# A change to a kernel

A Trainium2 kernel in raw Bass. Each change is traced through the code before it is run; then its result is given, and at the end why.

## The inputs

From the reference program:

~~~python
D_MODEL = 1024
BATCH = 1
SEQ = 256
DEPTH = 2
HEAD_DIM = 128
MOBA_HEADS = 4
RET_HEADS = 4
MOBA_BLOCK = 256
MOBA_TOPK = 3
MOBA_QCHUNK = 32
RET_CHUNK = 128
CONV_WIDTH = 3
PEER_HEADS = 8
PEER_NKEYS = 128
PEER_NEXPERTS = PEER_NKEYS * PEER_NKEYS
PEER_TOPK = 16
PEER_DKEY = 256
PEER_TOKCHUNK = 128
ROPE_THETA = 10000.0
EPS = 1e-6
N_EVEN = (DEPTH + 1) // 2
N_ODD = DEPTH // 2
MOBA_W = MOBA_HEADS * HEAD_DIM
RET_W = RET_HEADS * HEAD_DIM
EVEN_SPLITS = (MOBA_W, MOBA_W, MOBA_W, RET_W, RET_W, RET_W, RET_W)
EVEN_IN = sum(EVEN_SPLITS)
EVEN_OUT_IN = MOBA_W + RET_W
DEPTH_2 = 1
N_META = 16
BLOCK = 128
PAD_FRONT = BLOCK - N_META
HEAD_DIM_2 = 64
FOX_HEADS = 8
SWA_Q_HEADS = 8
SWA_KV_HEADS = 2
WINDOW = 128
N_BUCKETS = 32
MAX_DISTANCE = 128
D_FF = 2816
NEG = -1e30
FORGET_BIAS_INIT = 2.0
FOX_W = FOX_HEADS * HEAD_DIM_2
SWA_QW = SWA_Q_HEADS * HEAD_DIM_2
SWA_KVW = SWA_KV_HEADS * HEAD_DIM_2
D_IN = 3 * FOX_W + FOX_HEADS + SWA_QW + 2 * SWA_KVW + 2 * D_MODEL
def setup_inputs(seed=0):
    out = dict(first_inputs(seed))
    for name, value in second_inputs(seed + 1).items():
        if name != "x":
            out[name + "_2"] = value
    return out
def setup_inputs(seed=0):
    import zlib
    import numpy as np
    out = dict(_drawn_inputs(seed))
    spreads = {}
    factors = {'norm_ffn': 4.555,
     'forget_bias_2': 38.912,
     'fox_q_norm_2': 3.734,
     'fox_k_norm_2': 4.102,
     'swa_q_norm_2': 5.887,
     'swa_k_norm_2': 5.759,
     'swa_sinks_2': 8.0}
    for name, (base, spread) in spreads.items():
        noise = np.random.default_rng([zlib.crc32(name.encode()), seed]).standard_normal(out[name].shape)
        drawn = base * np.exp(spread * noise) if base else spread * noise
        out[name] = __import__('jax').numpy.asarray(drawn.astype(out[name].dtype))
    for name, factor in factors.items():
        out[name] = (out[name] * factor).astype(out[name].dtype)
    return out
~~~

## The kernel

This version passes the check below. Parts that the changes do not touch are left out, as marked.

~~~python
from contextlib import ExitStack
import numpy as np
import concourse.bass as bass
from concourse import mybir
ALU = mybir.AluOpType
ACT = mybir.ActivationFunctionType
AX = mybir.AxisListType
F32 = mybir.dt.float32
F32R = mybir.dt.float32r
F16 = mybir.dt.float16
U32 = mybir.dt.uint32
P = 128
D = 1024
K = D // P
S = 256
META = 16
TA = META + S
XS = slice(META, TA)
ALL = slice(0, TA)
NT = S // P
EPS = 1e-6
NEG = -1e30
HEADS = 4
RING = 4
# ... lines 25 to 27 left out
NKEYS = 128
PH = 8
TOPK = 16
GATE_SCALE = 2.0 ** 15
CANDS = 4 * TOPK + 4 * (TOPK - 4)
CHUNKS = NKEYS
FF = 2816
FC = FF // P
FOXH = 8
HD2 = 64
DX = 384
DM = 272
# ... lines 40 to 66 stand in the diff
    for u in range(units + lag + 1):
        if u < units:
            items.append(("score", u))
        if u > lag and (u - lag) % NT == 0:
            items.append(("mix", (u - lag) // NT - 1))
        if lag <= u < units + lag:
            items.append(("turn", u - lag))
# ... lines 74 to 79 left out
MIX_ITEMS = [("proj", 0), ("proj", 1), ("proj", 2), ("proj", 3), ("mean", 0), ("proj", 4), ("proj", 5), ("mean", 1), ("val", 0), ("lastval", 0), ("mean", 2),
             ("proj", 6), ("mean", 3), ("proj", 7), ("mean", 4), ("val", 1), ("lastval", 1), ("mean", 5), ("proj", 8), ("mean", 6), ("forget", 0),
# ... lines 82 to 101 left out
ITEMS_OF = {"up": 1, "upcoef": 3, "pair": 1, "down": 0}
SLOTS_OF = {"up": 1, "upcoef": 1, "pair": 2, "down": 1}
# ... lines 104 to 116 left out
W0 = {}
_n = 0
for _name, _count in STAGES:
    W0[_name] = _n
    _n += _count
def plan_slots():
    slots, base = [], {}
    def linear(name, items, kinds, array, first=0):
        base[name] = len(slots)
        n = first
        for i, (kind, j) in enumerate(items):
            if kind in kinds:
                last = items.index(("lastval", j)) if ("lastval", j) in items and kind == "val" else i
                for _ in range(2 if kind == "val" else 1):
                    slots.append((array, n, D, ("item", W0[name] + last)))
                    n += 1
# ... lines 133 to 149 left out
        for x, (kind, e, h, steps) in enumerate(SEGMENTS):
# ... lines 151 to 170 left out
SLOTS, SLOT0 = plan_slots()
# ... lines 172 to 175 left out
CONST = {}
# ... lines 177 to 180 left out
    CONST[_name] = (_n, _n + _count)
    _n += _count
N_CONST = _n
# ... lines 184 to 187 left out
        self.sem, self.n = sem, 0
    def up(self):
        self.n += 1
        return 1
def build(nc, a):
    with ExitStack() as ctx:
        def sb(name, shape, dt=F32):
            return ctx.enter_context(nc.sbuf_tensor(name, shape, dt))
        def sem(name):
            return ctx.enter_context(nc.semaphore(name))
        stream = sb("stream", [P, K, TA])
# ... lines 199 to 203 left out
        const = sb("const", [P, N_CONST])
        rstd = sb("rstd", [P, TA])
# ... lines 206 to 225 left out
        keys4 = sb("keys4", [P, NKEYS, 4], F16)
        small = sb("small", [P, 16])
        ranks = sb("ranks", [P, TOPK, 4], F16)
# ... lines 229 to 232 left out
        work = ctx.enter_context(nc.psum_tensor("work", [P, 4, 512], F32))
# ... lines 234 to 236 left out
        ident, iota = cst("ident"), cst("iota")
        gains = cst("gains").rearrange("p (n k) -> p n k", k=K)
        conv = cst("conv").rearrange("p (w k) -> p w k", k=K)
        eps_col, eps64_col, eps2_col = small[:, 0:1], small[:, 1:2], small[:, 5:6]
        gain45, root4 = lead_gain[:, 0, :], lead_gain[:, 1, :]
# ... lines 242 to 255 left out
        decay = early[:, 2 * S:].rearrange("p (h n) -> p h n", h=HEADS)
# ... lines 257 to 261 left out
        silu1 = view("even", [HEADS, S])
# ... lines 263 to 268 left out
        att1_hi, att1_lo = [view("even", [2 * HEADS, S], arena_parts) for _ in range(2)]
# ... lines 270 to 320 left out
        table = view("mix", [FOXH])
        onehot = view("mix", [DTAB])
        table_out = view("mix", [DTAB])
        sinks = view("mix", [FOXH])
# ... lines 325 to 332 stand in the diff
        chunk_ready, chunk_used = sem("chunk_ready"), sem("chunk_used")
        hi_ready, lo_ready = sem("hi_ready"), sem("lo_ready")
        squares_ready, plain_ready, lead_ready = sem("squares_ready"), sem("plain_ready"), sem("lead_ready")
        square_used, raw_lead, raw_ready = sem("square_used"), sem("raw_lead"), sem("raw_ready")
        coef_read, hots_used = sem("coef_read"), sem("hots_used")
        stream_block = sem("stream_block")
        normed_ready, stream_ready = sem("normed_ready"), sem("stream_ready")
# ... lines 340 to 346 stand in the diff
        mixed_ready = sem("mixed_ready")
        zy_ready = sem("zy_ready")
        gate_diff_ready, gate_exp_ready, picks_ready = sem("gate_diff_ready"), sem("gate_exp_ready"), sem("picks_ready")
        hots_ready, hots_read = sem("hots_ready"), sem("hots_read")
# ... lines 351 to 356 left out
        gains_ready, lead_hi, lead_lo, lead_square = sem("gains_ready"), sem("lead_hi"), sem("lead_lo"), sem("lead_square")
# ... lines 358 to 364 left out
        vec = Tally(sem("vec_step"))
        own = Tally(sem("act_step"))
        def done(w):
            return bank_done[w % 4], w // 4 + 1
        def freed(w):
            return bank_free[w % 4], w // 4 + 1
        def plain(n, k, cols):
            return gate_b[:, k, :] if n in (1, 3) else normed[:, k, cols]
        def even_bank(kind, j):
            return W0["even"] + EVEN_BANKS.index((kind, j))
        def wait_bank(pe, w):
            if w >= 4:
                pe.wait_ge(*freed(w - 4))
# ... lines 378 to 386 left out
        def split_hi(act, n, i=0, slots=4, step=1):
            if n >= RING:
                act.wait_ge(*used_by_pe(n - RING, i, step))
            act.wait_ge(landed[n % RING], i * (16 * slots // RING) + 16 * (n // RING + 1))
            width = SLOTS[n][2]
            act.activation(ring_hi[:, n % RING, 0:width], ring[:, n % RING, 0:width], ACT.Copy).then_inc(hi_ready, 1)
        def split_lo(eng, n, i=0, slots=4):
            eng.wait_ge(hi_ready, i * slots + (n + 1))
            width = SLOTS[n][2]
            eng.tensor_tensor(ring_lo[:, n % RING, 0:width], ring[:, n % RING, 0:width], ring_hi[:, n % RING, 0:width].bitcast(F32), ALU.subtract).then_inc(lo_ready, 1)
        def product3(pe, out, n, k, hi, lo, start, stop, **more):
            m = n % RING
            w_hi, w_lo = ring_hi[:, m, k * P:(k + 1) * P], ring_lo[:, m, k * P:(k + 1) * P]
            pe.matmul(out, w_hi, hi, start=start, stop=False, **more)
            pe.matmul(out, w_hi, lo, start=False, stop=False, **more)
            return pe.matmul(out, w_lo, hi, start=False, stop=stop, **more)
# ... lines 403 to 410 left out
        def _(sp):
            def load(n):
                src, width = source(n)
                if n >= RING:
                    sp.wait_ge(lo_ready, n - RING + 1)
                sp.dma_start(ring[:, n % RING, 0:width], src).then_inc(landed[n % RING], 16)
            def expert_loads(l):
                for x, (kind, e, h, steps) in enumerate(SEGMENTS):
                    base, per = SLOT0[f"expert{l}.{x}"], 4 * SLOTS_OF[kind]
                    for q in range(per):
                        load(base + q)
                    with sp.Fori(0, steps // 4 - 1) as i:
                        for q in range(per, 2 * per):
                            n = base + q
# ... lines 425 to 433 stand in the diff
            n = RING
            for l in range(2):
                while n < SLOT0[f"expert{l}.0"]:
                    load(n)
# ... lines 438 to 440 left out
            while n < len(SLOTS):
                load(n)
                n += 1
            sp.wait_ge(stream_ready, 7)
            sp.dma_start(a["out"], stream[:, :, XS]).then_inc(stored, 16)
            sp.wait_ge(stored, 16)
        @block.gpsimd
        def _(pool):
# ... lines 449 to 451 left out
            for x, slots in enumerate(POOL_SLOTS):
                if x % 3 == 0:
# ... lines 454 to 457 left out
                    pool.dma_start(desk[:, 0:16 * NKEYS], a[f"subkey{x // 3}"]).then_inc(keys_in, 16)
                pool.wait_ge(lo_ready, slots[0])
# ... lines 460 to 483 left out
        def _(pe):
            def norm(n, cols):
# ... lines 486 to 499 left out
            def project_two(w, n, cols, ready, count, hi=normed_hi, lo=normed_lo, then=lambda k: None):
# ... lines 501 to 503 left out
                pe.wait_ge(lo_ready, n + 2)
                for k in range(K):
                    pe.wait_ge(ready, count + k + 1)
                    for x in range(2):
                        mm = product3(pe, work[:, (w + x) % 4, 0:width], n + x, k, hi[:, k, cols], lo[:, k, cols], k == 0, k == K - 1)
                        if k == K - 1:
                            mm.then_inc(bank_done[(w + x) % 4], 1)
# ... lines 511 to 513 left out
            def values(w, n, slots, tiles):
                wait_bank(pe, w)
                pe.wait_ge(lo_ready, n + slots)
# ... lines 517 to 526 left out
                mm.then_inc(bank_done[w % 4], 1)
            def even():
                n = SLOT0["even"]
                for kind, j in EVEN_ITEMS:
                    w = even_bank(kind, j) if (kind, j) in EVEN_BANKS else None
                    bank = work[:, w % 4, :] if w is not None else None
                    h, t = j // NT, j % NT
                    if kind == "proj":
                        project(w, n, XS, ready=first_lo if j == 0 else None)
                        n += 1
                    elif kind == "gate":
                        project(w, n, XS)
                        n += 1
                    elif kind == "val":
# ... lines 541 to 546 stand in the diff
                        wait_bank(pe, w)
                        pe.wait_ge(first_rstd, 1)
                        for t in range(NT):
                            mm = pe.transpose(bank[:, t * P:(t + 1) * P], rstd[:, t * P:(t + 1) * P], ident)
                        mm.then_inc(bank_done[w % 4], 1)
                    elif kind == "score":
                        wait_bank(pe, w)
                        pe.wait_ge(turned_ready, EVEN_PROJ.index(HEADS + h) + 1)
                        pe.matmul(bank[:, 0:P * (t + 1)], qk1[:, h, t * P:(t + 1) * P], qk1[:, HEADS + h, 0:P * (t + 1)],
                                  start=True, stop=True).then_inc(bank_done[w % 4], 1)
                    elif kind == "turn":
                        wait_bank(pe, w)
                        pe.wait_ge(probs_ready, j + 1)
                        for b in range(t + 1):
                            mm = pe.transpose(bank[:, b * P:(b + 1) * P], scores1[:, j % 4, b * P:(b + 1) * P], ident)
                        mm.then_inc(bank_done[w % 4], 1)
                    elif kind == "mix":
                        wait_bank(pe, w)
                        for t in range(NT):
                            pe.wait_ge(*freed(even_bank("turn", NT * j + t)))
                        pe.wait_ge(*freed(even_bank("val", j // 2)))
                        pe.matmul(bank[:, 0:P], val1[:, j, 0, :], prob1[:, j % 2, 0, 0:P], start=True, stop=True)
                        pe.matmul(bank[:, P:S], val1[:, j, 0, :], prob1[:, j % 2, 0, P:S], start=True, stop=False)
                        pe.matmul(bank[:, P:S], val1[:, j, 1, :], prob1[:, j % 2, 1, P:S], start=False, stop=True).then_inc(bank_done[w % 4], 1)
                    elif kind == "inner":
                        wait_bank(pe, w)
                        pe.wait_ge(turned_ready, EVEN_PROJ.index(3 * HEADS + j) + 1)
                        q, k = qk1[:, 2 * HEADS + j, :], qk1[:, 3 * HEADS + j, :]
                        pe.matmul(bank[:, 0:S], k[:, 0:P], q[:, 0:S], start=True, stop=True)
                        pe.matmul(bank[:, S:S + P], k[:, P:S], q[:, P:S], start=True, stop=True).then_inc(bank_done[w % 4], 1)
                    elif kind == "outer":
                        wait_bank(pe, w)
                        pe.wait_ge(inner_ready, j + 1)
                        pe.wait_ge(*freed(even_bank("val", (HEADS + j) // 2)))
                        v = val1[:, HEADS + j, :, :]
                        pe.matmul(bank[:, 0:P], v[:, 0, :], inner1[:, j % 2, 0:P], start=True, stop=True)
                        pe.matmul(bank[:, P:S], v[:, 0, :], inner1[:, j % 2, P:S], start=True, stop=False)
                        pe.matmul(bank[:, P:S], v[:, 1, :], inner1[:, j % 2, S:S + P], start=False, stop=True).then_inc(bank_done[w % 4], 1)
                    elif kind == "mean":
# ... lines 586 to 591 stand in the diff
                    w = W0[name] + c
                    wait_bank(pe, w)
                    for y, k in enumerate([*first, *range(K, blocks)] if c == 0 else range(blocks)):
                        if k % K == 0:
                            pe.wait_ge(lo_ready, n + k // K + 1)
                        if c == 0:
                            pe.wait_ge(*ready(k))
                        mm = product3(pe, work[:, w % 4, 0:width], n + k // K, k % K, hi(k), lo(k), y == 0, y == blocks - 1)
                        if k % K == K - 1 and k < blocks - 1 and blocks > K:
                            mm.then_inc(part_used, 1)
                    mm.then_inc(bank_done[w % 4], 1)
                    n += -(-blocks // K)
            def peer(l):
                n = SLOT0[f"query{l}"]
                for i, (kind, j) in enumerate(QUERY_ITEMS):
# ... lines 607 to 613 left out
                    elif kind == "rstd":
# ... lines 615 to 618 left out
                        mm.then_inc(bank_done[w % 4], 1)
                    else:
                        t, g = j
                        wait_bank(pe, w)
                        pe.wait_ge(keys_in, 16 * (l + 1))
# ... lines 624 to 627 left out
                        mm.then_inc(bank_done[w % 4], 1)
                def up(n, w, i=0, slots=4, step=1, coef_item=None):
                    pe.wait_ge(bank_free[w % 4], i * step + w // 4)
                    pe.wait_ge(lo_ready, i * slots + (n + 1))
                    for k in range(K):
                        mm = product3(pe, work[:, w % 4, 0:S], n, k, normed_hi[:, k, XS], normed_lo[:, k, XS], k == 0, k == K - 1)
                        if coef_item is not None and k == K // 2 - 1:
                            coefficients(*coef_item, i)
                    mm.then_inc(bank_done[w % 4], 1)
# ... lines 637 to 659 left out
                for x, (kind, e, h, steps) in enumerate(SEGMENTS):
                    w0, base, per, step = W0[f"expert{l}.{x}"], SLOT0[f"expert{l}.{x}"], 4 * SLOTS_OF[kind], ITEMS_OF[kind]
# ... lines 662 to 683 left out
                    tail = 4 if x == 0 or e is not None and e + steps == CHUNKS else 0
# ... lines 685 to 732 left out
            def mix():
                w0, n = W0["mix"], SLOT0["mix"]
# ... lines 735 to 798 left out
            def attend():
                w0, n_before = W0["att"], HEADS * NT
                pe.wait_ge(qk2_ready, 8)
                pe.wait_ge(forget_lo, 1)
                for i, (kind, u) in enumerate(ATT_ITEMS):
# ... lines 804 to 806 left out
                    if kind == "score":
# ... lines 808 to 810 left out
                        half = slice((h % 2) * HD2, (h % 2 + 1) * HD2)
# ... lines 812 to 818 left out
                        mm.then_inc(bank_done[w % 4], 1)
                        half_gate(u // 16, u % 16)
                    elif kind == "turn":
# ... lines 822 to 826 left out
                        mm.then_inc(bank_done[w % 4], 1)
                    else:
# ... lines 829 to 832 left out
                        half = slice((h % 2) * HD2, (h % 2 + 1) * HD2)
                        for t in range(NT):
                            pe.wait_ge(*freed(w0 + ATT_ITEMS.index(("turn", NT * u + t))))
                        if u == 0:
                            pe.wait_ge(*freed(W0["mix"] + MIX_ITEMS.index(("swaval", 0))))
                        for b in range(NT + 1):
                            rows, t = min(P, TA - b * P), max(b - 1, 0)
                            v = val2[0:rows, h // 2, b, (h % 2) * HD2:(h % 2 + 1) * HD2] if fox else \
                                val2[0:rows, 4, b, (h // 4) * HD2:(h // 4 + 1) * HD2]
                            mm = pe.matmul(work[half, w % 4, t * P:S], v, prob2[0:rows, u % 2, b, t:NT, :].rearrange("p t q -> p (t q)"),
                                           start=(b == 0), stop=(b == NT), skip_group_check=True)
                        mm.then_inc(bank_done[w % 4], 1)
# ... lines 845 to 854 stand in the diff
            peer(1)
            feed_forward(1, ALL)
            mix()
            attend()
            branch()
            linear("mixout", lambda k: normed_hi[:, k, XS], lambda k: normed_lo[:, k, XS], S, lambda k: (branch_ready, k + 1))
            feed_forward(2, XS)
        @block.scalar
        def _(act):
# ... lines 864 to 868 left out
            def norm(n, cols, beside=lambda k: None):
# ... lines 870 to 874 left out
                act.wait_ge(*done(w))
                act.activation(rstd[:, 0:width], work[:, w % 4, 0:width], ACT.Sqrt, bias=eps_col).then_inc(bank_free[w % 4], 1)
# ... lines 877 to 883 left out
            def load_root():
                act.activation(small[:, 6:7], eps_col, ACT.Sqrt)
            def split_and_square(name, n, cols, widths=1):
                width = cols.stop - cols.start
                load_root()
                for c in range(K + 1):
                    if c < K:
                        split_to(SLOT0[name] + (c + 1) * widths - 1)
                    if c:
                        k = c - 1
                        act.wait_ge(*freed(W0[name] + k))
                        act.activation(raw_parts[n][0][:, k, :], stream[:, k, XS], ACT.Copy, scale=gains[:, n, k:k + 1]).then_inc(raw_lead, 1)
                        if k >= 3:
                            act.wait_ge(square_used, (K - 1) * SUMMED.index(n) + k - 2)
                        act.activation(square[:, k % 2, 0:width] if k else square_sum[:, 0:width], stream[:, k, cols], ACT.Square).then_inc(squares_ready, 1)
            def empty(w, dst, src, func=ACT.Copy):
# ... lines 900 to 913 stand in the diff
                n = SLOT0["even"]
                for kind, j in EVEN_ITEMS:
                    w = even_bank(kind, j) if (kind, j) in EVEN_BANKS else None
                    bank = work[:, w % 4, :] if w is not None else None
# ... lines 918 to 920 left out
                    if kind == "proj":
# ... lines 922 to 924 left out
                        act.wait_ge(*done(w))
                        act.activation(qk1raw[:, s % 4, :], bank[:, 0:S], ACT.Copy)
                        act.activation(qk1turn[0:HD2, s % 4, :], bank[HD2:P, 0:S], ACT.Copy, scale=-1.0)
                        act.activation(qk1turn[HD2:P, s % 4, :], bank[0:HD2, 0:S], ACT.Copy).then_inc(bank_free[w % 4], 1)
                    elif kind == "val":
                        act.wait_ge(*done(w))
                        act.wait_ge(*freed(even_bank("turnr", 0)))
                        act.activation(val1[:, 2 * j:2 * j + 2, 0, :], bank[:, 0:S].rearrange("p (h d) -> p h d", h=2), ACT.Copy, scale=small[:, 2:3])
                        act.activation(val1[:, 2 * j:2 * j + 2, 1, :], bank[:, S:2 * S].rearrange("p (h d) -> p h d", h=2), ACT.Copy, scale=small[:, 3:4]).then_inc(bank_free[w % 4], 1)
                    elif kind == "rstd":
                        act.wait_ge(first_done, 1)
                        act.activation(rstd[:, 0:S], acc[:, 0, 0:S], ACT.Sqrt, bias=eps_col).then_inc(first_root, 1)
                        act.wait_ge(gains_ready, 1)
                        act.activation(root4, root4, ACT.Sqrt, bias=eps_col).then_inc(own.sem, own.up())
                        act.wait_ge(own.sem, own.n)
                    elif kind == "turnr":
                        empty(w, small[:, 2:2 + NT], bank[:, 0:S].rearrange("p (t q) -> p t q", t=NT)[:, :, 0])
                    elif kind == "exp":
# ... lines 943 to 945 left out
                    elif kind == "turn":
                        h, t = j // NT, j % NT
                        if h >= 2:
                            act.wait_ge(*done(even_bank("mix", h - 2)))
                        empty(w, prob1[:, h % 2, 0:t + 1, t * P:(t + 1) * P], bank[:, 0:(t + 1) * P].rearrange("p (b q) -> p b q", q=P))
                    elif kind == "outer":
                        empty(w, ret1[:, j, :], bank[:, 0:S])
                        act.wait_ge(*freed(w))
                        act.activation(retsq[:, j, :], ret1[:, j, :], ACT.Square).then_inc(retsq_ready, 1)
# ... lines 955 to 962 stand in the diff
                    w = w0 + i
                    if kind == "score":
                        act.wait_ge(scores_ready, n_before + u + 1)
# ... lines 966 to 969 left out
                    elif kind == "turn":
                        turn_copy(w, u, i)
                        beside(u + 3)
            def peer(l):
# ... lines 974 to 1015 left out
                for x, (kind, e, h, steps) in enumerate(SEGMENTS):
# ... lines 1017 to 1022 left out
                    w0, base, slots, step = W0[f"expert{l}.{x}"], SLOT0[f"expert{l}.{x}"], SLOTS_OF[kind], ITEMS_OF[kind]
# ... lines 1024 to 1102 left out
            def mix():
                w0, n = W0["mix"], SLOT0["mix"]
# ... lines 1105 to 1157 left out
            def attend():
                w0 = W0["att"]
# ... lines 1160 to 1194 left out
        def _(dve):
# ... lines 1196 to 1207 left out
            def norm(n, cols, beside=lambda k: None):
# ... lines 1209 to 1214 left out
                dve.reciprocal(rstd[:, 0:width], rstd[:, 0:width]).then_inc(vec.sem, vec.up())
# ... lines 1216 to 1219 left out
                for k in range(K + 1):
                    beside(k)
                    if k < K:
                        dve.scalar_tensor_tensor(plain(n, k, cols), stream[:, k, cols], gains[:, n, k:k + 1], rstd[:, 0:width], ALU.mult, ALU.mult
                                                 ).then_inc(plain_ready, 1)
                    if k:
                        dve.wait_ge(lead_ready, first + k)
# ... lines 1227 to 1240 stand in the diff
                    step()
            def even():
                n = SLOT0["even"]
                for kind, j in EVEN_ITEMS:
                    w = even_bank(kind, j) if (kind, j) in EVEN_BANKS else None
# ... lines 1246 to 1248 left out
                    elif kind == "rstd":
                        dve.wait_ge(first_root, 1)
                        dve.reciprocal(rstd[:, 0:S], rstd[:, 0:S]).then_inc(first_rstd, 1)
                        dve.wait_ge(first_rstd, 1)
                        dve.wait_ge(early_in, 16)
                        for x in (cos, sin):
                            dve.tensor_tensor(x, x, rstd[:, 0:S], ALU.mult).then_inc(vec.sem, vec.up())
                        step()
                    elif kind == "rot":
                        s = EVEN_PROJ.index(j)
                        dve.wait_ge(*freed(even_bank("proj", j)))
                        dve.tensor_tensor(qk1[:, j, :], qk1raw[:, s % 4, :], cos, ALU.mult).then_inc(vec.sem, vec.up())
                        dve.tensor_tensor(rot_tmp[:, s % 2, :], qk1turn[:, s % 4, :], sin, ALU.mult).then_inc(vec.sem, vec.up())
                        step()
                        dve.tensor_tensor(qk1[:, j, :], qk1[:, j, :], rot_tmp[:, s % 2, :], ALU.add).then_inc(turned_ready, 1)
                    elif kind == "exp":
# ... lines 1265 to 1267 left out
                        if j >= 4:
                            dve.wait_ge(*done(even_bank("turn", j - 4)))
                        dve.wait_ge(*done(b))
                        dve.scalar_tensor_tensor(row, work[:, b % 4, 0:P * (t + 1)], P ** -0.5, cst("causal")[:, (1 - t) * P:S], ALU.mult, ALU.add).then_inc(bank_free[b % 4], 1)
# ... lines 1272 to 1275 left out
                    elif kind == "norm":
# ... lines 1277 to 1281 left out
                        dve.tensor_scalar(row, row, total, None, ALU.mult).then_inc(probs_ready, 1)
                    elif kind == "out":
                        b = even_bank("mix", j)
                        dve.wait_ge(*done(b))
                        dve.tensor_copy(att1_hi[:, j, :], work[:, b % 4, 0:S]).then_inc(vec.sem, vec.up())
                        step()
                        dve.tensor_tensor(att1_lo[:, j, :], work[:, b % 4, 0:S], att1_hi[:, j, :].bitcast(F32), ALU.subtract).then_inc(bank_free[b % 4], 1)
                    elif kind == "decay":
                        b = even_bank("inner", j)
                        dve.wait_ge(*done(b))
                        if j >= 2:
                            dve.wait_ge(*done(even_bank("outer", j - 2)))
                        dve.tensor_tensor(inner1[:, j % 2, :], work[:, b % 4, 0:384], decay[:, j, :], ALU.mult).then_inc(bank_free[b % 4], 1)
                        dve.wait_ge(*freed(b))
                        dve.engine_nop().then_inc(inner_ready, 1)
                    elif kind == "unit":
                        dve.wait_ge(*freed(even_bank("mean", j)))
                        dve.reciprocal(retms[:, j, :], retms[:, j, :]).then_inc(vec.sem, vec.up())
                        step()
# ... lines 1301 to 1308 stand in the diff
                        dve.tensor_tensor(ret1[:, j, :], ret1[:, j, :], silu1[:, j, :], ALU.mult).then_inc(vec.sem, vec.up())
                        step()
                        parts(HEADS + j, slice(0, S), ret1[:, j, :], mixed_ready, att1_hi, att1_lo)
            def soft_rows(items, name, scores, n_before, term, width_of, sink, out, beside=lambda u: None):
                w0 = W0[name]
                normalised = [0]
                def normalise_to(last):
                    while normalised[0] <= last:
# ... lines 1317 to 1322 left out
                        dve.tensor_scalar(row, row, total, None, ALU.mult).then_inc(probs_ready, 1)
                        normalised[0] += 1
                for i, (kind, u) in enumerate(items):
# ... lines 1326 to 1328 left out
                    if kind == "score":
                        normalise_to(u - 2)
                        if u >= 4:
                            dve.wait_ge(*done(w0 + items.index(("turn", u - 4))))
                        dve.wait_ge(*done(w))
                        dve.scalar_tensor_tensor(row, work[:, w % 4, 0:n], *term(u)).then_inc(bank_free[w % 4], 1)
# ... lines 1335 to 1394 left out
            def choose(l):
# ... lines 1396 to 1407 left out
                for t in range(NT):
# ... lines 1409 to 1458 left out
                    gate = chosen[:, t, 2, :].rearrange("p (k h) -> p h k", h=PH)
# ... lines 1460 to 1465 left out
            def peer(l):
# ... lines 1467 to 1513 left out
                for x, (kind, e, h, steps) in enumerate(SEGMENTS):
                    if x == 0:
                        continue
                    w0, base, slots, pace = W0[f"expert{l}.{x}"], SLOT0[f"expert{l}.{x}"], SLOTS_OF[kind], ITEMS_OF[kind]
# ... lines 1518 to 1607 left out
            def feed_forward(x, cols):
                width = cols.stop - cols.start
                for i, (kind, c) in enumerate(FFN_ITEMS):
                    split_to(SLOT0[f"ffn{x}"] + i)
                    w = W0[f"ffn{x}"] + i
                    if kind == "ffgate":
# ... lines 1614 to 1617 left out
                        elif 8 <= c <= 10:
                            half = 4 >> (c - 8)
# ... lines 1620 to 1645 left out
            def mix():
                w0, n = W0["mix"], SLOT0["mix"]
                dve.wait_ge(const2_in, 16 * 7)
                for i, (kind, j) in enumerate(MIX_ITEMS):
# ... lines 1650 to 1676 left out
                    elif kind == "table":
                        lo, hi = ((0, DX), (DX, DTAB))[j]
                        dve.wait_ge(*done(w))
                        dve.tensor_copy(table_out[0:FOXH, lo:hi], work[0:FOXH, w % 4, 0:hi - lo]).then_inc(bank_free[w % 4], 1)
                        dve.wait_ge(*freed(w))
                        dve.engine_nop().then_inc(table_ready, 1)
            def attend():
                def out(w, u):
                    x, h = u // FOXH, u % FOXH
                    half = slice((h % 2) * HD2, (h % 2 + 1) * HD2)
                    src = work[half, w % 4, 0:S]
                    dve.tensor_copy(att2_hi[half, x, h // 2, :], src).then_inc(vec.sem, vec.up())
                    step()
                    dve.tensor_tensor(att2_lo[half, x, h // 2, :], src, att2_hi[half, x, h // 2, :].bitcast(F32), ALU.subtract).then_inc(bank_free[w % 4], 1)
# ... lines 1691 to 1699 left out
                soft_rows(ATT_ITEMS, "att", scores2, HEADS * NT, term, lambda u: META + P * (u % NT + 1), lambda u: u >= FOXH * NT, out,
                          lambda u: split_to(SLOT0["gates"] + (u - 1) // 2))
            def branch():
                for c in range(K):
# ... lines 1704 to 1707 left out
                    for x in range(2):
                        dve.wait_ge(*done(w + x))
                        dve.tensor_tensor(mix_t[:, b, x, :], work[:, (w + x) % 4, 0:S], gate2[x][:, c, :], ALU.mult).then_inc(bank_free[(w + x) % 4], 1)
                    for x in range(2):
                        dve.wait_ge(*freed(w + x))
# ... lines 1713 to 1723 stand in the diff
            even()
            residual("evenout", 1, XS, squares=1)
            peer(0)
            odd()
# ... lines 1728 to 1731 left out
            norm(6, ALL, first_rows)
# ... lines 1733 to 1736 left out
            norm(7, XS)
            feed_forward(2, XS)
            residual("ffn2out", 7, XS, 0.5, 3)
def fixed_arrays():
    f = np.float32
    c = {"ident": np.eye(P, dtype=f), "inv_d": np.full((P, P), 1.0 / D, f), "inv_head": np.full((P, P), 1.0 / P, f)}
    half = P // 2
    c["inv_half"] = np.kron(np.eye(2), np.full((HD2, HD2), 1.0 / HD2)).astype(f)
    c["iota"] = np.tile(np.arange(P, dtype=f), (P, 1))
# ... lines 1746 to 1770 left out
def kernel(**inputs):
# ... lines 1772 to 1779 left out
    const, late = fixed_arrays()
    gains = [x["norm_mix"][0], x["norm_ffn"][0], x["norm_mix"][1], x["norm_ffn"][1], x["final_norm"],
# ... lines 1782 to 1828 left out
~~~

## The check

Each version is built for the chip and then run in the instruction-level simulator with its race detector on. The run must end, and the outputs must be finite and agree with the reference within bounds. A version can fail by a data race, a semaphore race, a deadlock, NaN or inf, wrong values, a read of memory that it has not written, or a refusal by the build. The simulator fills memory that was never written with NaN and refuses most reads of bytes that still belong to an earlier tile.

## Change 1, to the kernel above

~~~diff
--- before.py
+++ after.py
@@ -40,27 +40,32 @@
 DTAB = DX + DM
 NB = 32
 EVEN_ITEMS = [
-    ("proj", 0), ("proj", 4), ("sum", 0), ("proj", 1), ("rstd", 0), ("rot", 0), ("rot", 4), ("proj", 5), ("rot", 1), ("turnr", 0),
-    ("score", 0), ("proj", 2), ("exp", 0), ("rot", 5), ("norm", 0),
-    ("turn", 0), ("score", 1), ("proj", 6), ("exp", 1), ("rot", 2), ("norm", 1),
-    ("turn", 1), ("score", 2), ("val", 0), ("exp", 2), ("rot", 6), ("norm", 2),
-    ("mix", 0), ("turn", 2), ("score", 3), ("proj", 3), ("exp", 3), ("norm", 3), ("out", 0),
-    ("turn", 3), ("score", 4), ("proj", 7), ("exp", 4), ("rot", 3), ("norm", 4),
-    ("turn", 4), ("score", 5), ("val", 1), ("exp", 5), ("rot", 7), ("norm", 5),
-    ("mix", 1), ("turn", 5), ("score", 6), ("proj", 8), ("exp", 6), ("norm", 6), ("out", 1),
-    ("mix", 2), ("turn", 6), ("score", 7), ("proj", 12), ("exp", 7), ("rot", 8), ("norm", 7), ("out", 2),
-    ("turn", 7), ("val", 2), ("rot", 12),
-    ("mix", 3), ("inner", 0), ("proj", 9), ("decay", 0), ("out", 3),
-    ("outer", 0), ("proj", 13), ("rot", 9), ("proj", 10), ("rot", 13),
-    ("mean", 0), ("inner", 1), ("proj", 14), ("decay", 1), ("rot", 10), ("unit", 0),
-    ("outer", 1), ("proj", 11), ("rot", 14),
-    ("mean", 1), ("inner", 2), ("proj", 15), ("decay", 2), ("rot", 11), ("unit", 1), ("val", 3), ("rot", 15),
-    ("inner", 3), ("outer", 2), ("gate", 0), ("decay", 3), ("mean", 2), ("outer", 3), ("gate", 1), ("raw", 0), ("unit", 2),
-    ("mean", 3), ("gate", 2), ("raw", 1), ("silu", 0), ("silu", 1), ("tail", 0), ("unit", 3), ("tail", 1),
-    ("gate", 3), ("raw", 2), ("silu", 2), ("tail", 2), ("raw", 3), ("silu", 3), ("tail", 3)]
+    ("proj", 0), ("proj", 4), ("gate", 0), ("sum", 0), ("rstd", 0), ("proj", 8), ("rot", 0), ("rot", 4), ("proj", 12), ("turnr", 0),
+    ("score", 0), ("exp", 0), ("rot", 8), ("norm", 0), ("val", 0),
+    ("turn", 0), ("score", 1), ("exp", 1), ("rot", 12), ("norm", 1), ("proj", 1),
+    ("turn", 1), ("inner", 0), ("decay", 0), ("rot", 1), ("proj", 5),
+    ("mix", 0), ("out", 0), ("rot", 5), ("val", 2),
+    ("score", 2), ("exp", 2), ("outer", 0), ("norm", 2), ("proj", 9),
+    ("turn", 2), ("score", 3), ("exp", 3), ("rot", 9), ("norm", 3), ("proj", 13),
+    ("turn", 3), ("rot", 13), ("proj", 2),
+    ("mix", 1), ("out", 1), ("inner", 1), ("decay", 1), ("rot", 2), ("proj", 6),
+    ("outer", 1), ("rot", 6), ("proj", 10),
+    ("score", 4), ("exp", 4), ("rot", 10), ("norm", 4), ("val", 1),
+    ("turn", 4), ("score", 5), ("exp", 5), ("norm", 5), ("proj", 14),
+    ("turn", 5), ("mean", 0), ("mean", 1), ("unit", 0), ("rot", 14), ("proj", 11),
+    ("mix", 2), ("out", 2), ("inner", 2), ("decay", 2), ("unit", 1), ("rot", 11), ("val", 3),
+    ("outer", 2), ("proj", 15),
+    ("mean", 2), ("unit", 2), ("rot", 15), ("gate", 1),
+    ("inner", 3), ("decay", 3), ("raw", 0), ("raw", 1), ("silu", 0), ("silu", 1), ("proj", 3),
+    ("outer", 3), ("tail", 0), ("rot", 3), ("proj", 7),
+    ("mean", 3), ("unit", 3), ("tail", 1), ("rot", 7), ("gate", 2),
+    ("score", 6), ("exp", 6), ("score", 7), ("exp", 7), ("raw", 2), ("norm", 6), ("norm", 7), ("silu", 2), ("tail", 2), ("gate", 3),
+    ("turn", 6), ("turn", 7), ("raw", 3), ("silu", 3), ("mix", 3), ("out", 3), ("tail", 3)]
 EVEN_BANKS = [item for item in EVEN_ITEMS if item[0] in ("proj", "val", "gate", "turnr", "score", "turn", "mix", "inner", "outer", "mean")]
 EVEN_PROJ = [j for kind, j in EVEN_ITEMS if kind == "proj"]
 EVEN_SLOT = {"proj": lambda j: [j], "val": lambda j: [16 + 2 * j, 17 + 2 * j], "gate": lambda j: [24 + j]}
+EARLY_GATES = (0, 1)
+LATE_BLOCKS = (3, 7)
 EVEN_IN = [s for kind, j in EVEN_BANKS if kind in EVEN_SLOT for s in EVEN_SLOT[kind](j)]
 def attention_items(units, lag=3):
     items = []
@@ -325,8 +330,9 @@
         w_forget = view("mix", [K, FOXH])
         mix_y = view("after", [2, S])
         mix_t = view("after", [2, 2, S])
-        x_in, early_in, meta_in = sem("x_in"), sem("early_in"), sem("meta_in")
-        const_in, const2_in, keys_in = sem("const_in"), sem("const2_in"), sem("keys_in")
+        x_in = [sem("x_in0"), sem("x_in1")]
+        early_in, meta_in = sem("early_in"), sem("meta_in")
+        const_in, gains_in, const2_in, keys_in = sem("const_in"), sem("gains_in"), sem("const2_in"), sem("keys_in")
         landed = [sem(f"landed{r}") for r in range(RING)]
         bank_done = [sem(f"bank_done{b}") for b in range(4)]
         bank_free = [sem(f"bank_free{b}") for b in range(4)]
@@ -340,7 +346,7 @@
         turned_ready = sem("turned_ready")
         first_hi, first_lo, first_square = sem("first_hi"), sem("first_lo"), sem("first_square")
         first_sum, first_done, first_root, first_rstd = sem("first_sum"), sem("first_done"), sem("first_root"), sem("first_rstd")
-        silu1_ready = sem("silu1_ready")
+        raw1_ready, silu1_ready = sem("raw1_ready"), sem("silu1_ready")
         scores_ready, exp_ready, probs_ready = sem("scores_ready"), sem("exp_ready"), sem("probs_ready")
         inner_ready = sem("inner_ready")
         retsq_ready, retstd_ready = sem("retsq_ready"), sem("retstd_ready")
@@ -425,9 +431,14 @@
                             array, index, _, _ = SLOTS[n]
                             sp.wait_ge(lo_ready, i * per + (n - RING + 1))
                             sp.dma_start(ring[:, n % RING, :], a[array][i * 4 + index]).then_inc(landed[n % RING], 16)
-            sp.dma_start(const[:, :], a["const"]).then_inc(const_in, 16)
-            sp.dma_start(stream[:, :, XS], a["x"]).then_inc(x_in, 16)
-            for n in range(RING):
+            g0, g1 = CONST["gains"]
+            sp.dma_start(const[:, g0:g1], a["const"][:, g0:g1]).then_inc(gains_in, 16)
+            for x, half in enumerate((slice(0, K // 2), slice(K // 2, K))):
+                sp.dma_start(stream[:, half, XS], a["x"][:, half, :]).then_inc(x_in[x], 16)
+            load(0)
+            sp.dma_start(const[:, 0:g0], a["const"][:, 0:g0]).then_inc(const_in, 16)
+            sp.dma_start(const[:, g1:], a["const"][:, g1:]).then_inc(const_in, 16)
+            for n in range(1, RING):
                 load(n)
             sp.dma_start(early, a["early"]).then_inc(early_in, 16)
             sp.dma_start(stream[:, :, 0:META], a["meta"]).then_inc(meta_in, 16)
@@ -541,6 +552,7 @@
                         values(w, n, 2, [META, META + P])
                         n += 2
                     elif kind == "sum":
+                        pe.wait_ge(const_in, 32)
                         pe.wait_ge(first_sum, 1)
                         pe.matmul(acc[:, 0, 0:S], cst("inv_d"), squares[:, 0, XS], start=True, stop=True).then_inc(first_done, 1)
                     elif kind == "turnr":
@@ -586,6 +598,20 @@
                         wait_bank(pe, w)
                         pe.wait_ge(retsq_ready, j + 1)
                         pe.matmul(bank[:, 0:S], cst("inv_head"), retsq[:, j, :], start=True, stop=True).then_inc(bank_done[w % 4], 1)
+            def even_out():
+                n, w0 = SLOT0["evenout"], W0["evenout"]
+                soon = [k for k in range(K) if k not in LATE_BLOCKS]
+                order = [(c, k) for ks in (soon, LATE_BLOCKS) for c in range(2) for k in ks] + [(c, k) for c in range(2, K) for k in range(K)]
+                for c, k in order:
+                    w = w0 + c
+                    if k == 0:
+                        wait_bank(pe, w)
+                        pe.wait_ge(lo_ready, n + c + 1)
+                    if c == 0:
+                        pe.wait_ge(*(freed(even_bank("mix", k)) if k < HEADS else (mixed_ready, k - HEADS + 1)))
+                    mm = product3(pe, work[:, w % 4, 0:S], n + c, k, att1_hi[:, k, :], att1_lo[:, k, :], k == 0, k == K - 1)
+                    if k == K - 1:
+                        mm.then_inc(bank_done[w % 4], 1)
             def linear(name, hi, lo, width, ready, blocks=K, first=range(K)):
                 n = SLOT0[name]
                 for c in range(K):
@@ -845,10 +871,8 @@
             def branch():
                 for c, x in [(1, 0), (0, 1), (1, 1)] + [(c, x) for c in range(2, K) for x in range(2)]:
                     branch_item(c, x)
-            pe.wait_ge(const_in, 16)
             even()
-            linear("evenout", lambda k: att1_hi[:, k, :], lambda k: att1_lo[:, k, :], S,
-                   lambda k: freed(even_bank("mix", k)) if k < HEADS else (mixed_ready, k - HEADS + 1))
+            even_out()
             peer(0)
             odd()
             linear("oddout", lambda k: z2_hi[:, k, :], lambda k: z2_lo[:, k, :], S, lambda k: (zy_ready, k + 1))
@@ -900,14 +924,14 @@
                 act.wait_ge(*done(w))
                 act.activation(dst, src, func).then_inc(bank_free[w % 4], 1)
             def first_parts():
-                act.wait_ge(const_in, 16)
-                act.wait_ge(x_in, 16)
+                load_root()
+                act.wait_ge(gains_in, 16)
                 for k in range(K):
+                    act.wait_ge(x_in[2 * k // K], 16)
                     act.activation(normed_hi[:, k, XS], stream[:, k, XS], ACT.Copy, scale=gains[:, 0, k:k + 1]).then_inc(first_hi, 1)
                     if k == 3:
                         split_to(-2)
                 split_to(-1)
-                load_root()
                 for k in range(K):
                     act.activation(squares[:, k, XS], stream[:, k, XS], ACT.Square).then_inc(first_square, 1)
             def even():
@@ -955,8 +979,10 @@
                     elif kind == "mean":
                         act.wait_ge(*done(w))
                         act.activation(retms[:, j, :], bank[:, 0:S], ACT.Sqrt, bias=eps_col).then_inc(bank_free[w % 4], 1)
+                    elif kind == "gate" and j in EARLY_GATES:
+                        empty(w, silu1[:, j, :], bank[:, 0:S])
                     elif kind == "silu":
-                        act.wait_ge(*freed(even_bank("gate", j)))
+                        act.wait_ge(raw1_ready, j + 1)
                         act.activation(silu1[:, j, :], silu1[:, j, :], ACT.Silu).then_inc(silu1_ready, 1)
             def softmax(items, w0, name, scores, n_before, width_of, turn_copy, beside=lambda u: None):
                 for i, (kind, u) in enumerate(items):
@@ -1227,14 +1253,20 @@
                         dve.tensor_tensor(normed_lo[:, k - 1, cols], plain(n, k - 1, cols), normed_hi[:, k - 1, cols].bitcast(F32), ALU.subtract
                                           ).then_inc(normed_ready, 1)
             def first_parts():
-                dve.wait_ge(x_in, 16)
+                dve.wait_ge(gains_in, 16)
                 for k in range(K):
+                    dve.wait_ge(x_in[2 * k // K], 16)
                     dve.wait_ge(first_hi, k + 1)
                     dve.scalar_tensor_tensor(normed_lo[:, k, XS], stream[:, k, XS], gains[:, 0, k:k + 1], normed_hi[:, k, XS].bitcast(F32), ALU.mult, ALU.subtract
                                              ).then_inc(first_lo, 1)
                     if k == 3:
                         split_to(-2)
                 split_to(-1)
+                dve.tensor_tensor(root4, gains[:, 4, :], gains[:, 4, :], ALU.mult).then_inc(gains_ready, 1)
+                dve.tensor_tensor(gain45, gains[:, 4, :], gains[:, 5, :], ALU.mult).then_inc(vec.sem, vec.up())
+                dve.wait_ge(const_in, 32)
+                dve.tensor_copy(keys4[:, :, :], iota.unsqueeze(2).to_broadcast([P, NKEYS, 4]))
+                dve.tensor_copy(ranks[:, :, :], iota[:, 0:TOPK].unsqueeze(2).to_broadcast([P, TOPK, 4]))
                 dve.wait_ge(first_square, K)
                 for half in (4, 2, 1):
                     dve.tensor_tensor(squares[:, 0:half, XS], squares[:, 0:half, XS], squares[:, half:2 * half, XS], ALU.add).then_inc(*((first_sum, 1) if half == 1 else (vec.sem, vec.up())))
@@ -1301,8 +1333,14 @@
                         dve.tensor_tensor(ret1[:, j, :], ret1[:, j, :], retms[:, j, :], ALU.mult).then_inc(vec.sem, vec.up())
                     elif kind == "raw":
                         b = even_bank("gate", j)
-                        dve.wait_ge(*done(b))
-                        dve.tensor_tensor(silu1[:, j, :], work[:, b % 4, 0:S], rstd[:, 0:S], ALU.mult).then_inc(bank_free[b % 4], 1)
+                        if j in EARLY_GATES:
+                            dve.wait_ge(*freed(b))
+                            dve.tensor_tensor(silu1[:, j, :], silu1[:, j, :], rstd[:, 0:S], ALU.mult).then_inc(raw1_ready, 1)
+                        else:
+                            dve.wait_ge(*done(b))
+                            dve.tensor_tensor(silu1[:, j, :], work[:, b % 4, 0:S], rstd[:, 0:S], ALU.mult).then_inc(bank_free[b % 4], 1)
+                            dve.wait_ge(*freed(b))
+                            dve.engine_nop().then_inc(raw1_ready, 1)
                     elif kind == "tail":
                         step()
                         dve.wait_ge(silu1_ready, j + 1)
@@ -1713,11 +1751,6 @@
                     dve.tensor_tensor(mix_y[:, b, :], mix_t[:, b, 0, :], mix_t[:, b, 1, :], ALU.add).then_inc(vec.sem, vec.up())
                     step()
                     parts(c, XS, mix_y[:, b, :], branch_ready)
-            dve.wait_ge(const_in, 16)
-            dve.tensor_tensor(root4, gains[:, 4, :], gains[:, 4, :], ALU.mult).then_inc(gains_ready, 1)
-            dve.tensor_tensor(gain45, gains[:, 4, :], gains[:, 5, :], ALU.mult).then_inc(vec.sem, vec.up())
-            dve.tensor_copy(keys4[:, :, :], iota.unsqueeze(2).to_broadcast([P, NKEYS, 4]))
-            dve.tensor_copy(ranks[:, :, :], iota[:, 0:TOPK].unsqueeze(2).to_broadcast([P, TOPK, 4]))
             for x in normed_parts:
                 dve.memset(x[:, K * TA:].bitcast(F32), 0.0)
             first_parts()
~~~

### Trace

1. The hunks, in order.
- `EVEN_ITEMS` is reordered (57 bank users); `EARLY_GATES` and `LATE_BLOCKS` are added.
- `x_in` becomes two semaphores; `gains_in` and `raw1_ready` are new.
- SP splits the const load (gains, front, back) and the x load (halves of K), and moves `load(0)` forward.
- PE "sum" waits `const_in` 32; the wait of 16 before `even()` goes.
- `even_out()` replaces `linear("evenout")`, with c=0 and c=1 interleaved over two banks.
- ACT `first_parts`: `load_root()` first, new waits. ACT copies gates 0 and 1 into `silu1`; "silu" waits `raw1_ready`.
- DVE `first_parts`: new waits, and it takes over root4, gain45, keys4 and ranks. "raw" gets two forms. The old prologue goes.

2. Bank numbers in the new order: proj0 0, proj4 1, gate0 2, proj8 3, proj12 4, turnr 5, score0 6, val0 7, turn0 8, score1 9, proj1 10, turn1 11, inner0 12, proj5 13, mix0 14, val2 15, score2 16, outer0 17, proj9 18, turn2 19, score3 20. In the middle: score4 29, val1 30, turn4 31, score5 32, proj14 33, turn5 34, mean0 35, mean1 36, proj11 37, mix2 38, inner2 39, val3 40, outer2 41, proj15 42, mean2 43, gate1 44, inner3 45. At the end: proj3 46, outer3 47, proj7 48, mean3 49, gate2 50, score6 51, score7 52, gate3 53, turn6 54, turn7 55, mix3 56. That is 57 entries, each item once, so the next stage still starts 57 later.

3. Can `wait_bank` deadlock? It waits for `freed(w - 4)`. Every score is followed at once by its "exp", inner by "decay" and mix by "out", except where only ACT or DVE items stand between. ACT frees proj, val, turn, turnr, outer, mean and gates 0 and 1 at the item itself. The late gates are the odd ones: gate2 (50) is freed by DVE "raw 2" after "exp 7", which needs score7 (52), which needs `freed(48)` from ACT's proj7. The first user needing 50 is turn6 (54), after raw 2 in the list. gate3 (53) is freed by "raw 3", needed first by evenout c=0 (57). No wait points forward in the list.

4. Do counted semaphores match the order? `EVEN_PROJ` is 0,4,8,12,1,5,9,13,2,6,10,14,11,15,3,7, and the "rot" items run in exactly that order, so `turned_ready` counts agree. score0 waits for 2, score2 for 6, score4 for 10, score6 for 16; the rots of 4, 5, 6, 7 stand before them. inner0..3 wait for 4, 8, 12, 14; the rots of 12, 13, 14, 15 come earlier, and each q index is smaller.
For `qk1raw[:, s % 4]`, proj s must follow rot s-4: proj1 follows rot0, proj11 (s=12) follows rot2, proj7 (s=15) follows rot14. All hold. The ACT wait lines are left out.

5. Softmax and mix. norm 0..7, exp 0..7 and turn 0..7 are each ascending. "exp" for j≥4 waits done(turn j-4): turn3 precedes exp7. turn4 waits for done(mix0) and turn6 for done(mix1), both earlier. mix0 and mix1 need val0 (7); mix2 and mix3 need val1 (30), before mix2 (38). outer0 (17) needs val2 (15); outer2 (41) needs val3 (40).
Here exp6 and exp7 are both open before norm6, which the old list never had. `scores1[:, j % 4]` keeps rows 2 and 3 apart. Whether the per-row total has a column per j stands in lines 1277 to 1281, which are left out; no verdict from that.

6. Retention. outer j raises `retsq_ready` in order 0..3 and each mean follows. unit j follows mean j and waits for its free. decay2 follows outer0, decay3 follows outer1, so `inner1[:, j % 2]` is safe.

7. Early gates: who writes and reads `silu1[:, 0, :]`? ACT copies from bank 2 with `empty(w, silu1[:, j, :], bank[:, 0:S])` and raises `bank_free[2]` to 1. DVE "raw" waits `freed(b)`, multiplies in place by `rstd` (written behind `first_rstd`) and raises `raw1_ready`. ACT "silu" waits `raw1_ready, j + 1`. raw runs 0,1,2,3, so the counts identify the block. gate1 is bank 0 at count 12. For gates 2 and 3 DVE waits `freed(b)` on its own write, then a nop raises `raw1_ready`; since the write has completed by then, the nop signal is sound. `silu1` is now first written before "sum"; its neighbours in the "even" arena are left out, yet it is a view of that same stage, as the qk buffers are.

8. tail j follows silu j and unit j in the list; `step()` covers the DVE product into `ret1`, and `silu1_ready` covers ACT. Tails run in order, so `mixed_ready` counts hold.

9. `even_out`: w0=57 uses banks 1 and 2. soon = 0,1,2,4,5,6. The sequence is c=0 soon, c=1 soon, c=0 (3,7), c=1 (3,7), then c=2..7. start at k=0 is first in each bank and stop at k=7 last. The two open groups lie in different banks, so one `first_mm` cannot clear the other's bits; the Trainium skill's PSUM page limits a zero region to one bank on trn2. c=1 waits for no operand itself, but c=0 has waited for the same blocks earlier on the PE queue.
Could c=1 waiting for `lo_ready, n + 2` block c=0's done while DVE waits for that done? Slots: even uses 32 (16+8+4 for val as 2×4, plus gates), so n=32. `split_to(-2)` in `first_parts` must produce slot 0, so split_to runs at least two ahead. Gate3 holds slot 31, so splitting there reaches slot 33, given the same call in the left-out head of the loop. ACT's `split_and_square` also splits slot n+1 before waiting for freed(w0). No cycle appears. (The slot sum is 16 proj + 8 val + 4 gate = 28, so n=28 and gate3 holds 27; the lead of two is unchanged.)

10. Const and x loads. `const_in` receives 16+16; both printed waits ask for 32, which only both complete transfers meet, so the sharing hazard of the Trainium skill's DMA page does not arise. PE uses no const before "sum": proj0, proj4 and gate0 use ring and normed parts. Later ident and inv_head uses follow the wait. ACT's const use is ordered through `gains_in`. DVE reads iota only after 32. gains are guarded by `gains_in` on ACT and DVE. `x_in[2 * k // K]` is 0 for k=0..3 and 1 for k=4..7, matching the halves loaded. Whether gains lies at either edge of const, leaving an empty slice, is left out.

11. `load_root()` at the start reads `eps_col`. The old waits ahead of it were DMA semaphores and `landed`, which order no engine's write of `small`. So its order already came from elsewhere in the left-out code, before `first_parts`. The move loses nothing.

12. DVE moves: root4 reads gains after `gains_in`, and raises `gains_ready` before ACT's "rstd" item needs it. gain45 raises the vec tally, met by the next `step()`. DVE's wait for `const_in` needs only SP, whose DMAs ahead of it carry no waits. Nothing on PE is needed before `first_sum`.

13. Weighing: no fault found. The riskiest new access is PE's c=1 read in `even_out` with no wait of its own, closed by `order` placing c=0 of each block set first; the residual doubt is the left-out softmax total buffer. The forecast is a pass.

Verdict before the run: it passes the check (chance of passing: 79 in 100).

### Result

The version passed the check.

## Why change 1 passed

A near version failed with a semaphore race:

~~~text
SemaphoreRace: Activation (I-14590) waits for semaphore $100 x_in >= 16, which can be met by SP (I-53) (incremented it to 16) and also by SP (I-54) (incremented it to 32): on hardware the wait may pass after either.
~~~

From that version to this one:

~~~diff
--- before.py
+++ after.py
@@ -331,5 +331,6 @@
         mix_y = view("after", [2, S])
         mix_t = view("after", [2, 2, S])
-        x_in, early_in, meta_in = sem("x_in"), sem("early_in"), sem("meta_in")
+        x_in = [sem("x_in0"), sem("x_in1")]
+        early_in, meta_in = sem("early_in"), sem("meta_in")
         const_in, gains_in, const2_in, keys_in = sem("const_in"), sem("gains_in"), sem("const2_in"), sem("keys_in")
         landed = [sem(f"landed{r}") for r in range(RING)]
@@ -433,6 +434,6 @@
             g0, g1 = CONST["gains"]
             sp.dma_start(const[:, g0:g1], a["const"][:, g0:g1]).then_inc(gains_in, 16)
-            for half in (slice(0, K // 2), slice(K // 2, K)):
-                sp.dma_start(stream[:, half, XS], a["x"][:, half, :]).then_inc(x_in, 16)
+            for x, half in enumerate((slice(0, K // 2), slice(K // 2, K))):
+                sp.dma_start(stream[:, half, XS], a["x"][:, half, :]).then_inc(x_in[x], 16)
             load(0)
             sp.dma_start(const[:, 0:g0], a["const"][:, 0:g0]).then_inc(const_in, 16)
@@ -927,5 +928,5 @@
                 act.wait_ge(gains_in, 16)
                 for k in range(K):
-                    act.wait_ge(x_in, 16 * (2 * k // K + 1))
+                    act.wait_ge(x_in[2 * k // K], 16)
                     act.activation(normed_hi[:, k, XS], stream[:, k, XS], ACT.Copy, scale=gains[:, 0, k:k + 1]).then_inc(first_hi, 1)
                     if k == 3:
@@ -1255,5 +1256,5 @@
                 dve.wait_ge(gains_in, 16)
                 for k in range(K):
-                    dve.wait_ge(x_in, 16 * (2 * k // K + 1))
+                    dve.wait_ge(x_in[2 * k // K], 16)
                     dve.wait_ge(first_hi, k + 1)
                     dve.scalar_tensor_tensor(normed_lo[:, k, XS], stream[:, k, XS], gains[:, 0, k:k + 1], normed_hi[:, k, XS].bitcast(F32), ALU.mult, ALU.subtract
~~~

The split of the x load is where it could most easily have broken. SP issues two DMAs back to back, and ACT and DVE wait for the first half while the second is in flight. In the near version both added 16 to one `x_in`, and ACT waited `x_in >= 16`. The message says that wait "can be met by SP (I-53) (incremented it to 16) and also by SP (I-54)". The rule comes from the message, and the Trainium skill's DMA page agrees: a DMA posts its increments engine by engine, so two DMAs in flight on one semaphore can fill the count before the first has landed.

Here `.then_inc(x_in[x], 16)` gives each half its own semaphore. `x_in[2 * k // K]` is index 0 for k=0..3 and 1 for k=4..7, so each 16 means one whole half.

The two const loads still share `const_in`, but both printed waits ask for 32, the sum of both, which neither load alone can meet; `gains_in` carries the early part.

The other risk is `even_out`: c=1 has no operand wait, but `order` puts c=0 over the same blocks first on PE, and the two open groups lie in banks 1 and 2.

On a chip. No chip run of this version is shown, and a pass in the simulator leaves that open.

The trace in hindsight. The forecast was right. Step 10 decided it: separate semaphores for the x halves, 32 for the shared `const_in`.

Step 9 first said "even uses 32"; it corrected itself to 28, as 16+8+4 gives.

Step 3's "No wait points forward in the list" holds on a recount of the printed waits.

Step 5 left the softmax totals open and step 11 rested on left-out code for `eps_col`; the pass settles both for the simulator. Step 9's split lead also leaned on unseen `split_to` calls.

To carry over. When one load is split into several DMAs that a consumer waits for piece by piece, check that each piece has its own semaphore, or that every wait on a shared one asks for the full sum, or that each increment the wait does not count is ordered after the wait or after the increments it counts.
